# A change to a kernel

A Trainium2 kernel in raw Bass. Each change is traced through the code before it is run; then its result is given, and at the end why.

## The inputs

From the reference program:

~~~python
D_MODEL = 1024
BATCH = 1
SEQ = 256
DEPTH = 2
DEC_BATCH = 8
DEC_SEQ = 8
PAST_LEN = 2048
PAGE_SIZE = 128
MIX_WIDTH = D_MODEL
SGU_HEADS = 4
SGU_WIDTH = MIX_WIDTH // 2
SGU_HEAD_DIM = SGU_WIDTH // SGU_HEADS
CHUNK = 128
POOL_WINDOWS = (2, 4, 8, 16)
POOL_GROUPS = len(POOL_WINDOWS)
POOL_WIDTH = MIX_WIDTH - SGU_WIDTH
POOL_GROUP_DIM = POOL_WIDTH // POOL_GROUPS
POOL_BUF = max(POOL_WINDOWS) - 1
IN_WIDTH = 2 * SGU_WIDTH + POOL_WIDTH
D_FF = 7 * D_MODEL // 2
N_EXPERTS = 8
TOP_K = 2
N_DENSE = (DEPTH + 1) // 2
N_MOE = DEPTH // 2
EPS = 1e-6
kernel_name = 'hybrid_sgu_pool_adaln_decoder_step'
_drawn_inputs = setup_inputs
def setup_inputs(seed: int = 0) -> dict:
    key = jax.random.key(seed)
    ks = jax.random.split(key, 32)
    f32 = jnp.float32
    nrm = lambda k, shape, s: jax.random.normal(k, shape, f32) * s
    gain = lambda k, shape: 1.0 + nrm(k, shape, 0.02)
    return {
        'x_prompt': nrm(ks[0], (BATCH, SEQ, D_MODEL), 1.0),
        'x_sample': nrm(ks[1], (DEC_BATCH, DEC_SEQ, D_MODEL), 1.0),
        'state_pool': nrm(ks[2], (DEPTH, DEC_BATCH, POOL_BUF, POOL_WIDTH), 1.0),
        'c_prompt': nrm(ks[3], (BATCH, D_MODEL), 1.0),
        'c_sample': nrm(ks[4], (DEC_BATCH, D_MODEL), 1.0),
        'norm1_g': gain(ks[5], (DEPTH, D_MODEL)),
        'norm2_g': gain(ks[6], (DEPTH, D_MODEL)),
        'ada_w': nrm(ks[7], (DEPTH, D_MODEL, 6 * D_MODEL), 0.5 * D_MODEL ** -0.5),
        'ada_b': nrm(ks[8], (DEPTH, 6 * D_MODEL), 0.02),
        'w_in': nrm(ks[9], (DEPTH, D_MODEL, IN_WIDTH), D_MODEL ** -0.5),
        'v_norm_g': gain(ks[10], (DEPTH, SGU_WIDTH)),
        'v_norm_b': nrm(ks[11], (DEPTH, SGU_WIDTH), 0.02),
        'sgu_w': nrm(ks[12], (DEPTH, SGU_HEADS, CHUNK, CHUNK), CHUNK ** -0.5),
        'sgu_b': 1.0 + nrm(ks[13], (DEPTH, SGU_HEADS, CHUNK), 0.1),
        'pool_w': nrm(ks[14], (DEPTH, POOL_GROUPS, POOL_GROUP_DIM, POOL_GROUP_DIM), POOL_GROUP_DIM ** -0.5),
        'pool_scale': 1.0 + nrm(ks[15], (DEPTH, POOL_WIDTH), 0.1),
        'branch_a_g': gain(ks[16], (DEPTH, SGU_WIDTH)),
        'branch_b_g': gain(ks[17], (DEPTH, POOL_WIDTH)),
        'w_out': nrm(ks[18], (DEPTH, MIX_WIDTH, D_MODEL), MIX_WIDTH ** -0.5),
        'ffn_w1': nrm(ks[19], (N_DENSE, D_MODEL, D_FF), D_MODEL ** -0.5),
        'ffn_w3': nrm(ks[20], (N_DENSE, D_MODEL, D_FF), D_MODEL ** -0.5),
        'ffn_w2': nrm(ks[21], (N_DENSE, D_FF, D_MODEL), D_FF ** -0.5),
        'router_w': nrm(ks[22], (N_MOE, D_MODEL, N_EXPERTS), D_MODEL ** -0.5),
        'moe_w1': nrm(ks[23], (N_MOE, N_EXPERTS, D_MODEL, D_FF), D_MODEL ** -0.5),
        'moe_w3': nrm(ks[24], (N_MOE, N_EXPERTS, D_MODEL, D_FF), D_MODEL ** -0.5),
        'moe_w2': nrm(ks[25], (N_MOE, N_EXPERTS, D_FF, D_MODEL), D_FF ** -0.5),
        'final_g': gain(ks[26], (D_MODEL,)),
    }
def setup_inputs(seed=0):
    import zlib
    import numpy as np
    out = dict(_drawn_inputs(seed))
    spreads = {}
    factors = {'norm2_g': 3.449,
     'v_norm_g': 2.907,
     'v_norm_b': 2.82,
     'branch_a_g': 6.145,
     'branch_b_g': 6.316,
     'final_g': 2.777}
    for name, (base, spread) in spreads.items():
        noise = np.random.default_rng([zlib.crc32(name.encode()), seed]).standard_normal(out[name].shape)
        drawn = base * np.exp(spread * noise) if base else spread * noise
        out[name] = __import__('jax').numpy.asarray(drawn.astype(out[name].dtype))
    for name, factor in factors.items():
        out[name] = (out[name] * factor).astype(out[name].dtype)
    return out
~~~

## The kernel

This version passes the check below. Parts that the changes do not touch are left out, as marked.

~~~python
from contextlib import ExitStack
import numpy as np
import concourse.bass as bass
import concourse.mybir as mybir
F32 = mybir.dt.float32
F32R = mybir.dt.float32r
I32 = mybir.dt.int32
U32 = mybir.dt.uint32
ALU = mybir.AluOpType
ACT = mybir.ActivationFunctionType
AX = mybir.AxisListType
P = 128
D = 1024
KD = D // P
DEPTH = 2
NP_TOK = 256
NSEQ = 8
TS = 8
NS_TOK = NSEQ * TS
T = NP_TOK + NS_TOK
# ... lines 21 to 23 left out
ROWS = 1 + NSEQ
NMOD = 6 * KD
QROWS = 32
H = 4
HALF = 512
BUF = 15
WIN = (2, 4, 8, 16)
BIAS_ROW = 96
PADP = 16
DFF = 3584
B = 512
KB = B // P
# ... lines 36 to 38 left out
NV = 84
R_N1, R_N2, R_ADAB, R_PS, R_AG, R_BG, R_FG = 0, 8, 16, 64, 68, 72, 76
RAW = 6
SPL = 3
# ... lines 43 to 67 stand in the diff
S_IN = [START_S["in", l] for l in range(DEPTH)]
S_OUT = [START_S["out", l] for l in range(DEPTH)]
U_FFN, S_FFN = START["ffn", 0], START_S["ffn", 0]
# ... lines 71 to 87 left out
def write_program(nc, ctx, d, o):
# ... lines 89 to 102 left out
    modrow = sb("modrow", [P, B])
    cT = sb("cT", [P, KD, QROWS])
    fold = sb("fold", [P, ROWS])
    vec = sb("vec", [P, DEPTH, NV])
# ... lines 107 to 113 left out
    pw = sb("pw", [P, H, P])
# ... lines 115 to 163 left out
    (h_hi, h_lo, g_hi, g_lo), (ht_hi, ht_lo, xs_hi, xs_lo, gt_hi, gt_lo, sel) = views(
        "split", F32R,
        [(KD, T), (KD, T), (KB, T), (KB, T)],
        [(NBLK, D), (NBLK, D), (KD, P), (KD, P), (KB, P), (KB, P), (NBLK, P)])
    ((_, xtok, gw_raw, gs_raw, buf_raw), (uT, v_gelu, v_norm, wa, wb, wsa, wsb), (facc, _, silu_t),
     (_, _, e_silu, e_g, e_y, gat, gat1, gatT, oh, chosen, rank, over1, posn, tmpe)) = views(
# ... lines 170 to 176 left out
    g_f = silu_t
    yb = v_gelu.rearrange("p a b -> p (a b)")[:, 0:H * T].rearrange("p (a b) -> p a b", b=T)
# ... lines 179 to 184 left out
    ps = ctx.enter_context(nc.psum_tensor("ps", [P, 8, 512], F32))
    raw_in = [sem(f"raw_in{i}") for i in range(RAW)]
    hi_ready = sem("hi_ready")
    lo_ready = sem("lo_ready")
    split_used = sem("split_used")
    plain_used = sem("plain_used")
# ... lines 191 to 207 left out
    row_out = sem("row_out")
    row_tr = sem("row_tr")
    mod_add = sem("mod_add")
    x_cp = sem("x_cp")
    x_new = sem("x_new")
# ... lines 213 to 219 left out
    u_out = sem("u_out")
    v_out = sem("v_out")
# ... lines 222 to 224 left out
    v_done = sem("v_done")
    win_s = sem("win_s")
    d_done = sem("d_done")
    gate_mm = sem("gate_mm")
    ya_done = sem("ya_done")
    pool_mm = sem("pool_mm")
    yb_done = sem("yb_done")
    st_tr = sem("st_tr")
    st_cp = sem("st_cp")
# ... lines 234 to 237 left out
    f_hi = sem("f_hi")
    f_lo = sem("f_lo")
    f_add = sem("f_add")
# ... lines 241 to 264 left out
    mixed = sem("mixed")
# ... lines 266 to 275 left out
    def wblock(w, r, c):
        return w[r * B:(r + 1) * B, c * B:(c + 1) * B].rearrange("(k p) n -> p k n", p=P)
# ... lines 278 to 280 left out
    def dyn_units(w1, w3, w2, s):
        def blk(w, r):
            return w[r * B:(r + 1) * B, bass.ts(s, B)].rearrange("(k p) n -> p k n", p=P)
        down = w2[bass.ts(s - 1, B), :]
# ... lines 285 to 287 left out
    def _(sp):
        def load(u, src):
            if u >= RAW:
                plain, n = KIND[u - RAW]
                sp.wait_ge(plain_used if plain else lo_ready, n + 1)
            sp.dma_start(raw[:, u % RAW], src).then_inc(raw_in[u % RAW], 16)
        def load_ada(blocks):
# ... lines 295 to 317 stand in the diff
                slot = (U_FFN + 4 + j) % RAW
# ... lines 319 to 328 stand in the diff
                n = i * N_FFN + (S_MOE + j - RAW + 1)
                sp.wait_ge(lo_ready, n if s is None else n + s * 6)
                slot = (U_MOE + j) % RAW
                sp.dma_start(raw[:, slot], src).then_inc(raw_in[slot], 16)
            for j, src in enumerate(step_units(*w, 0)):
                put(j, src)
            with sp.Fori(1, NSTEP) as s:
                for j, src in enumerate(dyn_units(*w, s)):
# ... lines 337 to 343 stand in the diff
        n_items = sp.value_load(table[0:1, EXTRA_MAX:EXTRA_MAX + 1], min_val=E, max_val=E + EXTRA_MAX)
        with sp.If(n_items > E):
            with sp.Fori(E, n_items) as i:
# ... lines 347 to 349 left out
        for b in range(NBLK):
            n = BLK[b]
            sp.wait_ge(fin_cp, b + 1)
            dst = o[0][0, b * P:(b + 1) * P, :] if b < 2 else o[1].rearrange("b t d -> (b t) d")
            sp.dma_start(dst, xtok[0:n, b, :]).then_inc(y_stored, 16)
        sp.wait_ge(y_stored, 16 * NBLK)
        sp.wait_ge(stored, 16 * DEPTH * 3)
        sp.wait_ge(v_stored, 16 * DEPTH * 2)
    @block.gpsimd
    def _(gp):
# ... lines 360 to 364 left out
        def load_layer(l):
            gp.dma_start(pw[:], d['pool_w'][l].rearrange("g c e -> c g e")).then_inc(layer_in, 16)
# ... lines 367 to 370 left out
        g.memset(cT[:], 0.0).then_inc(c_zero, 1)
# ... lines 372 to 381 left out
        gp.dma_start(buf_raw[0:NSEQ * BUF], d['state_pool'].rearrange("l b r c -> (b r) l c")).then_inc(aux_in, 16)
        load_layer(0)
        for l in range(DEPTH):
            gp.dma_start(o[3][l, :, 0:BUF - TS, :], d['state_pool'][l, :, TS:BUF, :]).then_inc(stored, 16)
# ... lines 386 to 394 left out
        g.affine_select(out=gs[:], in_=gs[:], compare_op=ALU.is_ge, fill=0.0, base=P - NS_TOK,
                        pattern=[[0, DEPTH * H], [1, NS_TOK]], channel_multiplier=-1).then_inc(masked, 1)
        for l in range(DEPTH):
# ... lines 398 to 407 left out
            gp.wait_ge(v_done, l + 1)
            gp.dma_start(o[4][l, 0], v_norm[:, 1, :]).then_inc(v_stored, 16)
            gp.dma_start(o[5][l].rearrange("b t c -> (b t) c"), v_norm[NS_TOK:P, 2, :]).then_inc(v_stored, 16)
            gp.wait_ge(st_cp, l + 1)
            gp.dma_start(o[2][l, 0], pst[NS_TOK:NS_TOK + BUF]).then_inc(stored, 16)
            gp.dma_start(o[3][l, :, BUF - TS:, :], pst[0:NS_TOK]).then_inc(stored, 16)
            if l + 1 < DEPTH:
                gp.wait_ge(gate_mm, l + 1)
                gp.wait_ge(pool_mm, H * (l + 1))
                load_layer(l + 1)
    @block.scalar
    def _(act):
        a = nc.scalar
        cur = [0]
        def hi(s, n=None):
# ... lines 423 to 426 left out
            a.activation(w_hi[:, s % SPL], raw[:, u % RAW], ACT.Copy).then_inc(hi_ready, 1)
        def hi_loop(u0, s0, j, t, per):
            act.wait_ge(raw_in[(u0 + j) % RAW], t * 16 + 16 * ((u0 + j) // RAW + 1))
            act.wait_ge(split_used, per + (s0 + j - SPL + 1))
            a.activation(w_hi[:, (s0 + j) % SPL], raw[:, (u0 + j) % RAW], ACT.Copy).then_inc(hi_ready, 1)
        def hi_to(s):
            while cur[0] < s:
                hi(cur[0])
                cur[0] += 1
        act.dma_start(crow[0:1, :], d['c_prompt']).then_inc(c_in, 16)
        act.dma_start(crow[1:ROWS, :], d['c_sample']).then_inc(c_in, 16)
# ... lines 438 to 450 left out
        def ada(l, c):
            n = BLOCK[l, c]
# ... lines 453 to 465 stand in the diff
                    act.wait_ge(x_cp, k + 2)
                a.activation(sq[:, k:k + 2, :], x[:, k:k + 2, :], ACT.Square).then_inc(sq_ready, 1)
            std(4 * l + 3 * which, 0, D)
        def norm_affine(l, which):
            n = 2 * l + which
            if n == 2:
                hi_to(S_IN[l] + 2)
            for b in range(KD // 2 + 1):
                if b < KD // 2:
                    act.wait_ge(scaled, 4 * n + b + 1)
                    for k in (2 * b, 2 * b + 1):
                        a.activation(hf[:, k, 0:NP_TOK], hf[:, k, 0:NP_TOK], ACT.Identity,
                                     scale=gain[:, l, which, k, 0:1],
                                     bias=mod[:, l, 3 * KD * which + k, 0:1]).then_inc(affine, 1)
                if b >= 1 and n < 3:
                    act.wait_ge(affine, 8 * n + 2 * b)
# ... lines 482 to 498 stand in the diff
                a.activation(sp_[:, l, gi, :, BUF:], ps[:, gi, NP_TOK:T].rearrange("p (b t) -> p b t", t=TS),
                             ACT.Copy)
            a.activation(sps[:, :, 0:NS_TOK], ps[:, 0:H, NP_TOK:T], ACT.Copy)
            a.activation(sps[:, :, NS_TOK:], ps[:, 0:H, NP_TOK - BUF:NP_TOK], ACT.Copy).then_inc(p_out, 1)
# ... lines 503 to 505 left out
            a.activation(pst[0:NEWROWS], ps[0:NEWROWS, 4, :], ACT.Copy).then_inc(st_cp, 1)
        def mix_hi(l, k0, n_mix):
            for k in range(0, H, 2):
# ... lines 509 to 540 stand in the diff
        act.wait_ge(zeroed, 1)
        norm_std(0, 0)
        for key in FIRST_MOD[:-1]:
            ada(*key)
        hi_to(S_IN[0] + 2)
        ada(*FIRST_MOD[-1])
# ... lines 547 to 565 stand in the diff
        hi_to(s0 + 6)
        ffn_hi(s0 + 4, 1)
        u1, s1 = U_FFN + 4, S_FFN + 4
        with act.Fori(1, NSTEP - 1) as s:
# ... lines 570 to 572 left out
            act.wait_ge(f_lo, s)
            ffn_silu(t * 6 + (s1 + 2))
            for j in range(4, 8):
                hi_loop(u1, s1, j, t, t * 6)
            ffn_hi(t * 6 + (s1 + 6), s + 1)
        cur[0] = s1 + 6 * 5 + 2
# ... lines 579 to 590 stand in the diff
        for b in range(NBLK):
            n = BLK[b]
            act.wait_ge(tok_tr, b + 1)
            a.activation(ht_hi[0:n, b, :], ps[0:n, 2 + 2 * b:4 + 2 * b, :].rearrange("p a c -> p (a c)"),
                         ACT.Copy).then_inc(tok_hi, 1)
        act.wait_ge(top_done, 1)
        a.activation(etop[:], dtop[:], ACT.Exp).then_inc(exp_done, 1)
        def gather_out(n):
# ... lines 599 to 601 left out
            a.activation(xs_hi[:], ps[:, 5:7, :].rearrange("p a (b c) -> p (a b) c", c=P), ACT.Copy).then_inc(xhi, 1)
# ... lines 603 to 606 left out
        with act.Fori(0, n_items) as i:
# ... lines 608 to 611 left out
            def e_silu_step(s):
                act.wait_ge(split_used, i * N_FFN + (S_MOE + 2) if s is None else i * N_FFN + s * 6 + (S_MOE - 2 + 2))
                act.wait_ge(e_mu, i * NSTEP + 1 if s is None else i * NSTEP + s + 1)
                a.activation(e_silu[:], ps[:, 0, :], ACT.Silu).then_inc(e_si, 1)
            def gt_split(n):
                act.wait_ge(e_tr, n)
                a.activation(gt_hi[:], ps[:, 2, :].rearrange("p (a b) -> p a b", b=P), ACT.Copy).then_inc(e_hi, 1)
            e_up(0)
            e_up(1)
            act.wait_ge(split_used, i * N_FFN + S_MOE)
            act.wait_ge(scat_add, i * KD + 1)
            a.activation(e_y[:], ps[:, 3:5, :].rearrange("p a c -> p (a c)"), ACT.Copy).then_inc(y_cp, 1)
# ... lines 624 to 639 left out
            a.activation(gatT[:], ps[:, 1, 0:T], ACT.Copy).then_inc(gat_cp, 1)
        act.wait_ge(split_used, n_items * N_FFN + S_MOE)
        a.activation(e_y[:], ps[:, 3:5, :].rearrange("p a c -> p (a c)"), ACT.Copy).then_inc(y_end, 1)
        for k in range(0, KD, 2):
            act.wait_ge(x_new, 12 + k // 2 + 1)
            a.activation(sq[:, k:k + 2, :], x[:, k:k + 2, :], ACT.Square).then_inc(sq_ready, 1)
        std(8, 0, D)
        act.wait_ge(v_stored, 32 * DEPTH)
        for b in range(NBLK):
            n = BLK[b]
            act.wait_ge(fin_tr, b + 1)
            a.activation(xtok[0:n, b, :], ps[0:n, 2 + 2 * b:4 + 2 * b, :].rearrange("p a c -> p (a c)"),
                         ACT.Copy).then_inc(fin_cp, 1)
    @block.vector
    def _(ve):
        v = nc.vector
        steps = [0]
        cur = [0]
# ... lines 658 to 661 left out
        def lo(s):
            u = U_OF_SPLIT[s]
            ve.wait_ge(hi_ready, s + 1)
            v.tensor_tensor(w_lo[:, s % SPL], raw[:, u % RAW], w_hi[:, s % SPL].bitcast(F32),
                            ALU.subtract).then_inc(lo_ready, 1)
        def lo_loop(u0, s0, j, per):
            ve.wait_ge(hi_ready, per + (s0 + j + 1))
            v.tensor_tensor(w_lo[:, (s0 + j) % SPL], raw[:, (u0 + j) % RAW], w_hi[:, (s0 + j) % SPL].bitcast(F32),
                            ALU.subtract).then_inc(lo_ready, 1)
        def lo_to(s):
            while cur[0] < s:
                lo(cur[0])
                cur[0] += 1
# ... lines 675 to 679 left out
        v.tensor_copy(cT[:, :, 0:ROWS],
                      ps[:, 0, 0:KD * ROWS].rearrange("p (k r) -> p k r", r=ROWS)).then_inc(prep_cp, 1)
        ve.wait_ge(prep_tr, 2)
        v.tensor_copy(vec[:], ps[:, 1, 0:DEPTH * NV].rearrange("p (l n) -> p l n", n=NV)).then_inc(prep_cp, 1)
# ... lines 684 to 691 left out
        for l in range(DEPTH):
            ve.wait_ge(prep_tr, 13 + l)
            v.tensor_copy(sp_[:, l, :, :, 0:BUF],
                          ps[:, 4, 0:H * NSEQ * BUF].rearrange("p (g b r) -> p g b r", g=H, r=BUF)).then_inc(prep_cp, 1)
        ve.wait_ge(const, 1)
        ve.wait_ge(zeroed, 1)
        for gi, w in enumerate(WIN):
            ins = v.tensor_scalar(first[:, gi, :], iota[:, 0:PADP], 1.0, float(w), ALU.add, ALU.min)
        step(ins)
        step(v.reciprocal(rcnt[:], first[:]))
# ... lines 702 to 708 stand in the diff
            ve.wait_ge(mod_add, BLOCK[l, 6 * which + 3] + 1)
            r = (R_N1, R_N2)[which]
# ... lines 711 to 720 left out
        def norm(l, which):
            n = 2 * l + which
            if n:
                norm_rstd(l, which)
            def scale_pair(b):
                k = 2 * b
                if n:
                    norm_scale(k)
                smp_v = hf[:, k:k + 2, NP_TOK:T].rearrange("p k (b t) -> p k b t", t=TS)
                gn = gain[:, l, which, k:k + 2, 1:ROWS].unsqueeze(3).to_broadcast([P, 2, NSEQ, TS])
                sh = mod[:, l, 3 * KD * which + k:3 * KD * which + k + 2, 1:ROWS].unsqueeze(3).to_broadcast(
                    [P, 2, NSEQ, TS])
                step(v.tensor_tensor(smp_v, smp_v, gn, ALU.mult))
                v.tensor_tensor(smp_v, smp_v, sh, ALU.add).then_inc(scaled, 1)
            for b in range(KD // 2 + 1):
                if b < KD // 2:
                    scale_pair(b)
                if n == 2 and b == 0:
                    lo_to(S_IN[l] + 2)
                if b >= 1 and n < 3:
                    k = 2 * b - 2
                    ve.wait_ge(hhi, 4 * n + b)
                    ve.wait_ge(scaled, 4 * n + b)
# ... lines 744 to 751 stand in the diff
            for j in range(NBLK * H):
                ins = v.bn_stats(v_stat[:, j, :], v_gelu[:, j // H, (j % H) * P:(j % H + 1) * P])
            step(ins)
# ... lines 755 to 761 stand in the diff
            step(v.reciprocal(v_rstd[:], v_std[:]))
            for j in range(NBLK * H):
                cols = slice((j % H) * P, (j % H + 1) * P)
                ins = v.tensor_scalar(v_norm[:, j // H, cols], v_gelu[:, j // H, cols], v_mv[:, j, 0:1],
                                      v_rstd[:, j:j + 1], ALU.subtract, ALU.mult)
            step(ins)
            step(v.tensor_tensor(v_norm[:], v_norm[:], vng[:].unsqueeze(1).to_broadcast([P, NBLK, HALF]),
# ... lines 769 to 774 stand in the diff
            for j, w in enumerate(WIN):
                dst, half, lo_ = (wb if j % 2 else wa), w // 2, PADP - (16 - w)
                step(v.tensor_tensor(dst[:, j:, lo_:n], src[:, j:, lo_:n], src[:, j:, lo_ - half:n - half], ALU.add))
                src = dst
            ve.wait_ge(win_s, l + 1)
            for j, w in enumerate(WIN):
                ws, wss = (wa, wsa) if j % 2 == 0 else (wb, wsb)
                dj, djs = (wb, wsb) if j % 2 == 0 else (wa, wsa)
                v.scalar_tensor_tensor(out=dj[:, j, 2 * PADP:], in0=ws[:, j, 2 * PADP:], scalar=1.0 / w,
                                       in1=pp[:, j, 2 * PADP:], op0=ALU.mult, op1=ALU.subtract)
                v.scalar_tensor_tensor(out=djs[:, j, :, BUF:], in0=wss[:, j, :, BUF:], scalar=1.0 / w,
                                       in1=sp_[:, l, j, :, BUF:], op0=ALU.mult, op1=ALU.subtract)
                ins = v.tensor_tensor(first[:, j, :], ws[:, j, PADP:2 * PADP], rcnt[:, j, :], ALU.mult)
            step(ins)
            for j in range(H):
# ... lines 790 to 796 stand in the diff
                ins = v.scalar_tensor_tensor(out=hf[:, k0 + k, :], in0=src[:, k, :],
                                             scalar=vec[:, l, row + k:row + k + 1], in1=rstd[:],
# ... lines 799 to 823 stand in the diff
            for q in range(2):
                v.scalar_tensor_tensor(out=x[:, k + q, 0:NP_TOK], in0=src[:, q, 0:NP_TOK], scalar=gt[:, q, 0:1],
                                       in1=x[:, k + q, 0:NP_TOK], op0=ALU.mult, op1=ALU.add)
            if pairs[0]:
                ve.wait_ge(x_new, pairs[0])
            step(v.tensor_tensor(smp[:].rearrange("p k (b t) -> p k b t", t=TS),
                                 src[:, :, NP_TOK:T].rearrange("p k (b t) -> p k b t", t=TS),
                                 gt[:, :, 1:ROWS].unsqueeze(3).to_broadcast([P, 2, NSEQ, TS]), ALU.mult))
            v.tensor_tensor(x[:, k:k + 2, NP_TOK:T], x[:, k:k + 2, NP_TOK:T], smp[:], ALU.add).then_inc(x_new, 1)
            pairs[0] += 1
# ... lines 834 to 840 stand in the diff
        norm_rstd(0, 0)
        for k in range(0, KD, 2):
            norm_scale(k)
        for key in FIRST_MOD[:-1]:
# ... lines 845 to 848 left out
        norm(0, 0)
        project_in(0)
# ... lines 851 to 877 stand in the diff
        ffn_lo(1)
        with ve.Fori(1, NSTEP - 1) as s:
            per = (s - 1) * 6
# ... lines 881 to 906 stand in the diff
        v.memset(gatT[:], 0.0)
        v.memset(facc[:], 0.0)
# ... lines 909 to 929 left out
        for b in range(NBLK):
            n = BLK[b]
            ve.wait_ge(tok_hi, b + 1)
            v.tensor_tensor(ht_lo[0:n, b, :], ps[0:n, 2 + 2 * b:4 + 2 * b, :].rearrange("p a c -> p (a c)"),
                            ht_hi[0:n, b, :].bitcast(F32), ALU.subtract).then_inc(tok_lo, 1)
# ... lines 935 to 986 left out
        with ve.Fori(0, n_items) as i:
            def e_lo_unit(j, s=None):
                lo_loop(U_MOE, S_MOE, j, i * N_FFN if s is None else i * N_FFN + s * 6)
            def e_mul(s):
                if s is None:
                    ve.wait_ge(split_used, i * N_FFN + (S_MOE + 4))
                    ve.wait_ge(e_si, i * NSTEP + 1)
                else:
                    ve.wait_ge(split_used, i * N_FFN + s * 6 + (S_MOE - 2 + 4))
                    ve.wait_ge(e_si, i * NSTEP + s + 1)
                v.tensor_tensor(e_g[:], e_silu[:], ps[:, 1, :], ALU.mult).then_inc(e_mu, 1)
            def gt_split(n):
                ve.wait_ge(e_hi, n)
                v.tensor_tensor(gt_lo[:], ps[:, 2, :].rearrange("p (a b) -> p a b", b=P),
                                gt_hi[:].bitcast(F32), ALU.subtract).then_inc(e_lo, 1)
            for j in range(3):
                e_lo_unit(j)
            for k in range(KD):
                ve.wait_ge(scat, i * KD + k + 1)
                v.tensor_tensor(facc[:, k, :], facc[:, k, :], ps[:, 5 + k % 3, 0:T], ALU.add).then_inc(scat_add, 1)
# ... lines 1007 to 1046 left out
    def _(pe):
        t_ = nc.tensor
# ... lines 1049 to 1062 left out
        for k in range(KD):
# ... lines 1064 to 1067 left out
                ins = t_.transpose(ps[:, 2 + k % 2, b * P:b * P + n], xtok[0:n, b, k * P:(k + 1) * P],
                                   ident[0:n, 0:n])
# ... lines 1070 to 1082 stand in the diff
            n = BLOCK[l, c]
            pe.wait_ge(row_out, n + 1)
            if n >= 1:
                pe.wait_ge(mod_add, n)
# ... lines 1087 to 1093 stand in the diff
            for key in blocks:
                ada(*key)
                if before:
                    ada_tr(*before)
                before = key
            return before
        def sum_squares(n_sq, k0, k1, bank):
            for k in range(k0, k1):
                if k % 2 == 0:
                    pe.wait_ge(sq_ready, n_sq + (k - k0) // 2 + 1)
# ... lines 1104 to 1132 left out
        def unit(s):
            pe.wait_ge(lo_ready, s + 1)
            return w_hi[:, s % SPL], w_lo[:, s % SPL]
# ... lines 1136 to 1144 stand in the diff
                        if c == 0:
                            pe.wait_ge(h_ready, 12 * l + kk // 2 + 1)
                        if c == 1:
# ... lines 1148 to 1151 left out
                        else:
                            for m in range(4):
                                mc = slice(m * P, (m + 1) * P)
# ... lines 1155 to 1159 left out
        def state_rows(l):
            pe.wait_ge(p_out, 2 * (l + 1))
            pe.wait_ge(v_out, l + 1)
# ... lines 1163 to 1165 left out
        def mix_gate(l):
            pe.wait_ge(masked, 1)
            pe.wait_ge(v_done, l + 1)
            pe.wait_ge(layer_in, 64 * (l + 1))
            for h in range(H):
# ... lines 1171 to 1177 left out
                t_.matmul(ps[:, h, tk], v_norm[NS_TOK:P, 2, hc], gs[NS_TOK:P, l, h, :], start=True, stop=False)
                ins = t_.matmul(ps[:, h, tk], bias_one,
# ... lines 1180 to 1212 stand in the diff
                        for m in range(4):
                            mc = slice(m * P, (m + 1) * P)
                            out = ps[:, 4 * c + m, 0:T]
                            t_.matmul(out, wh[:, k, mc], h_hi[:, kk, 0:T], start=(kk == 0), stop=False)
                            t_.matmul(out, wh[:, k, mc], h_lo[:, kk, 0:T], start=False, stop=False)
                            ins = t_.matmul(out, wl[:, k, mc], h_hi[:, kk, 0:T], start=False, stop=(kk == KD - 1))
# ... lines 1219 to 1229 stand in the diff
                for m in range(4):
                    mc = slice(m * P, (m + 1) * P)
                    out = ps[:, bank0 + m, 0:T]
                    t_.matmul(out, wh[:, k, mc], h_hi[:, kk, 0:T], start=(kk == 0), stop=False)
# ... lines 1234 to 1247 stand in the diff
            sl = (S_FFN + 4 + j) % SPL
            return w_hi[:, sl], w_lo[:, sl]
# ... lines 1250 to 1252 left out
        def ffn_down(s):
            pe.wait_ge(f_lo, s)
        with pe.Fori(1, NSTEP) as s:
            per = (s - 1) * 6
            for j in range(4):
                if j == 0:
                    pe.wait_ge(f_add, s * 2 - 1)
# ... lines 1260 to 1266 stand in the diff
            down(*ffn_unit(4, per), 0)
            pe.wait_ge(f_mul, s + 1)
# ... lines 1269 to 1282 stand in the diff
        pe.wait_ge(scaled, 16)
        pe.wait_ge(affine, 32)
# ... lines 1285 to 1321 left out
        with pe.Fori(0, n_items) as i:
            def e_unit(j, s=None):
                k = i * N_FFN if s is None else i * N_FFN + s * 6
                pe.wait_ge(lo_ready, k + (S_MOE + j + 1))
# ... lines 1326 to 1402 left out
~~~

## The check

Each version is built for the chip and then run in the instruction-level simulator with its race detector on. The run must end, and the outputs must be finite and agree with the reference within bounds. A version can fail by a data race, a semaphore race, a deadlock, NaN or inf, wrong values, a read of memory that it has not written, or a refusal by the build. The simulator fills memory that was never written with NaN and refuses most reads of bytes that still belong to an earlier tile.

## Change 1, to the kernel above

~~~diff
--- before.py
+++ after.py
@@ -43,25 +43,41 @@
 EXTRA_MAX = 4
 N_IN, N_OUT, N_FFN = 6, 4, 6 * NSTEP
 FIRST_MOD = [(0, c) for c in range(4)]
-MIXER_MOD = ([(0, c) for c in range(4, 12)], [(1, c) for c in range(6, 12)])
-NORM_MOD = {1: [(1, c) for c in range(4)], 2: [(1, 4), (1, 5)]}
-PARTS = [("ada", FIRST_MOD), ("in", 0), ("ada", MIXER_MOD[0]), ("out", 0), ("ada", NORM_MOD[1]), ("ffn", 0),
-         ("ada", NORM_MOD[2]), ("in", 1), ("ada", MIXER_MOD[1]), ("out", 1)]
+IN_MOD = [[(l, c) for c in range(4, 10)] for l in range(DEPTH)]
+GATE_MOD = [[(l, 10), (l, 11)] for l in range(DEPTH)]
+NEXT_MOD = [(1, c) for c in range(4)]
+def mixer_parts(l):
+    parts = []
+    for j in range(N_IN):
+        parts += [("in", l, 1), ("ada", IN_MOD[l][j:j + 1])]
+    parts += [("out", l, 3), ("ada", GATE_MOD[l])]
+    return parts
+PARTS = ([("ada", FIRST_MOD)] + mixer_parts(0) + [("ada", NEXT_MOD[0:1]), ("out", 0, 1), ("ada", NEXT_MOD[1:]),
+         ("ffn", 0, N_FFN)] + mixer_parts(1) + [("out", 1, 1)])
 KIND = []
 BLOCK = {}
 START, START_S = {}, {}
 n_plain = n_split = 0
-for part, what in PARTS:
-    if part == "ada":
-        for key in what:
+for part in PARTS:
+    if part[0] == "ada":
+        for key in part[1]:
             BLOCK[key] = n_plain // 2
             KIND += [(True, n_plain), (True, n_plain + 1)]
             n_plain += 2
     else:
-        START[part, what], START_S[part, what] = len(KIND), n_split
-        for _ in range({"in": N_IN, "out": N_OUT, "ffn": N_FFN}[part]):
+        START.setdefault(part[0:2], len(KIND))
+        START_S.setdefault(part[0:2], n_split)
+        for _ in range(part[2]):
             KIND.append((False, n_split))
             n_split += 1
+ROW_BANK = {n: 6 + n % 2 for n in range(n_plain // 2)}
+FOLD_BANK = {n: 5 for n in range(n_plain // 2)}
+for l in range(DEPTH):
+    for key in IN_MOD[l]:
+        ROW_BANK[BLOCK[key]] = 7
+    for key in IN_MOD[l][1:3]:
+        FOLD_BANK[BLOCK[key]] = 0
+ROW_BANK[BLOCK[NEXT_MOD[1]]] = 7
 U_OF_PLAIN = [u for u, (plain, _) in enumerate(KIND) if plain]
 U_OF_SPLIT = [u for u, (plain, _) in enumerate(KIND) if not plain]
 U_MOE, S_MOE = len(KIND), n_split
@@ -295,23 +311,26 @@
             for l, c in blocks:
                 for r in range(2):
                     load(U_OF_PLAIN[2 * BLOCK[l, c] + r], wblock(d['ada_w'][l], r, c))
-        def load_in(l):
-            for c in range(3):
-                for r in range(2):
-                    load(U_OF_SPLIT[S_IN[l] + 2 * c + r], wblock(d['w_in'][l], r, c))
-        def load_out(l):
-            for c in range(2):
-                for r in range(2):
-                    load(U_OF_SPLIT[S_OUT[l] + 2 * c + r], wblock(d['w_out'][l], r, c))
+        def load_in(l, j):
+            load(U_OF_SPLIT[S_IN[l] + j], wblock(d['w_in'][l], j % 2, j // 2))
+        def load_out(l, j):
+            load(U_OF_SPLIT[S_OUT[l] + j], wblock(d['w_out'][l], j % 2, j // 2))
+        def load_mixer(l):
+            for j in range(N_IN):
+                load_in(l, j)
+                load_ada(IN_MOD[l][j:j + 1])
+            for j in range(3):
+                load_out(l, j)
+            load_ada(GATE_MOD[l])
         load_ada(FIRST_MOD)
-        load_in(0)
-        load_ada(MIXER_MOD[0])
-        load_out(0)
-        load_ada(NORM_MOD[1])
+        load_mixer(0)
+        load_ada(NEXT_MOD[0:1])
+        load_out(0, 3)
+        load_ada(NEXT_MOD[1:])
         w = (d['ffn_w1'][0], d['ffn_w3'][0], d['ffn_w2'][0])
         for j, src in enumerate(step_units(*w, 0)):
             load(U_FFN + j, src)
-        sp.wait_ge(plain_used, 2 * BLOCK[NORM_MOD[1][-1]] + 2)
+        sp.wait_ge(plain_used, 2 * BLOCK[NEXT_MOD[-1]] + 2)
         with sp.Fori(1, NSTEP) as s:
             for j, src in enumerate(dyn_units(*w, s)):
                 sp.wait_ge(lo_ready, s * 6 + (S_FFN + 4 - 6 + j - RAW + 1))
@@ -319,10 +338,8 @@
                 sp.dma_start(raw[:, slot], src).then_inc(raw_in[slot], 16)
         for j, src in enumerate(step_units(*w, NSTEP)):
             load(U_FFN + 4 + 6 * (NSTEP - 1) + j, src)
-        load_ada(NORM_MOD[2])
-        load_in(1)
-        load_ada(MIXER_MOD[1])
-        load_out(1)
+        load_mixer(1)
+        load_out(1, 3)
         def load_item(i, e):
             w = (d['moe_w1'][0, e], d['moe_w3'][0, e], d['moe_w2'][0, e])
             def put(j, src, s=None):
@@ -337,7 +354,8 @@
                     put(4 - 6 + j, src, s)
             for j, src in enumerate(step_units(*w, NSTEP)):
                 put(4 + 6 * (NSTEP - 1) + j, src)
-        sp.wait_ge(plain_used, 2 * BLOCK[MIXER_MOD[1][-1]] + 2)
+        sp.wait_ge(plain_used, 2 * BLOCK[GATE_MOD[1][-1]] + 2)
+        sp.wait_ge(lo_ready, S_MOE)
         with sp.Fori(0, E) as e:
             load_item(e, e)
         sp.wait_ge(routed, 1)
@@ -453,13 +471,15 @@
             act.wait_ge(plain_used, 2 * n + 2)
             if n >= 1:
                 act.wait_ge(row_tr, n)
-            a.activation(modrow[:], ps[:, 6 + n % 2, :], ACT.Copy).then_inc(row_out, 1)
+            a.activation(modrow[:], ps[:, ROW_BANK[n], :], ACT.Copy).then_inc(row_out, 1)
         def std(n, bank, width):
             act.wait_ge(ssum, n + 1)
             a.activation(stdt[:], ps[:, bank, 0:T], ACT.Sqrt, scale=1.0 / width, bias=eps[:]).then_inc(std_ready, 1)
         def norm_std(l, which):
             n = 2 * l + which
             for k in range(0, KD, 2):
+                if n == 1 and k == 4:
+                    hi_to(S_FFN + 2)
                 if n:
                     act.wait_ge(x_new, 4 * (n - 1) + k // 2 + 1)
                 else:
@@ -482,17 +502,23 @@
                     a.activation(h_hi[:, 2 * b - 2:2 * b, 0:T], hf[:, 2 * b - 2:2 * b, :], ACT.Copy).then_inc(hhi, 1)
         def project_in(l):
             s = S_IN[l]
-            hi_to(s + 3)
+            f = IN_MOD[l]
+            hi_to(s + 4)
+            ada(*f[0])
             act.wait_ge(split_used, s + 2)
             if l:
                 act.wait_ge(h_ready, 12 * l)
             a.activation(uT[:], ps[:, 0:H, 0:T], ACT.Gelu_apprx_tanh).then_inc(u_out, 1)
             hi_to(s + 5)
+            ada(*f[1])
+            hi_to(s + 6)
+            ada(*f[2])
             act.wait_ge(split_used, s + 4)
             a.activation(v_gelu[:], ps[:, 4:4 + NBLK, :], ACT.Gelu_apprx_tanh).then_inc(v_out, 1)
-            hi_to(s + 6)
+            ada(*f[3])
             act.wait_ge(v_var, l + 1)
             a.activation(v_std[:], v_mv[:, :, 1], ACT.Sqrt, bias=eps[:]).then_inc(v_sd, 1)
+            ada(*f[4])
             act.wait_ge(split_used, s + 6)
             a.activation(pp[:, :, PADP:], ps[:, 0:H, 0:NP_TOK], ACT.Copy).then_inc(p_out, 1)
             for gi in range(H):
@@ -509,32 +535,34 @@
                 act.wait_ge(mixed, n_mix + k // 2 + 1)
                 a.activation(h_hi[:, k0 + k:k0 + k + 2, 0:T], hf[:, k0 + k:k0 + k + 2, :], ACT.Copy).then_inc(mixed_hi, 1)
         def mixer(l):
-            f = MIXER_MOD[l]
+            ada(*IN_MOD[l][5])
+            hi_to(S_OUT[l] + 3)
+            def yb_copy(gi):
+                act.wait_ge(pool_mm, H * l + gi + 1)
+                a.activation(yb[:, gi, :], ps[:, 4, 0:T], ACT.Copy,
+                             scale=vec[:, l, R_PS + gi:R_PS + gi + 1]).then_inc(yb_done, 1)
+            yb_copy(0)
+            ada(*GATE_MOD[l][0])
+            yb_copy(1)
             act.wait_ge(ya_done, l + 1)
             for k in range(0, H, 2):
                 a.activation(sq[:, k:k + 2, :], uT[:, k:k + 2, :], ACT.Square).then_inc(sq_ready, 1)
-            ada(*f[0])
             std(4 * l + 1, 0, HALF)
-            mix_hi(l, 0, 4 * l)
-            ada(*f[1])
-            ada(*f[2])
-            act.wait_ge(v_done, l + 1)
-            for gi in range(H):
-                act.wait_ge(pool_mm, H * l + gi + 1)
-                a.activation(yb[:, gi, :], ps[:, 4, 0:T], ACT.Copy,
-                             scale=vec[:, l, R_PS + gi:R_PS + gi + 1]).then_inc(yb_done, 1)
+            yb_copy(2)
+            ada(*GATE_MOD[l][1])
+            yb_copy(3)
             for k in range(0, H, 2):
                 act.wait_ge(yb_done, H * l + k + 2)
                 a.activation(sq[:, H + k:H + k + 2, :], yb[:, k:k + 2, :], ACT.Square).then_inc(sq_ready, 1)
-            ada(*f[3])
+            act.wait_ge(mixed, 4 * l + 1)
+            if l == 0:
+                ada(*NEXT_MOD[0])
             std(4 * l + 2, 4, HALF)
+            mix_hi(l, 0, 4 * l)
             mix_hi(l, H, 4 * l + 2)
-            for key in f[4:-2]:
-                ada(*key)
-            hi_to(S_OUT[l] + 2)
-            for key in f[-2:]:
-                ada(*key)
             hi_to(S_OUT[l] + N_OUT)
+            if l == 0:
+                ada(*NEXT_MOD[1])
         def norm(l, which):
             norm_std(l, which)
             norm_affine(l, which)
@@ -547,19 +575,17 @@
         norm_affine(0, 0)
         project_in(0)
         mixer(0)
-        norm(0, 1)
-        for key in NORM_MOD[1][:-2]:
+        norm_std(0, 1)
+        for key in NEXT_MOD[2:]:
             ada(*key)
-        hi_to(S_FFN + 2)
-        for key in NORM_MOD[1][-2:]:
-            ada(*key)
+        norm_affine(0, 1)
         def ffn_silu(used):
             act.wait_ge(split_used, used)
             a.activation(silu_t[:], ps[:, 0:KB, 0:T], ACT.Silu).then_inc(f_silu, 1)
-        def ffn_hi(used, mul):
+        def ffn_hi(used, mul, out=g_hi):
             act.wait_ge(split_used, used)
             act.wait_ge(f_mul, mul)
-            a.activation(g_hi[:], g_f[:], ACT.Copy).then_inc(f_hi, 1)
+            a.activation(out[:, 0:KB, :], g_f[:], ACT.Copy).then_inc(f_hi, 1)
         s0 = S_FFN
         hi_to(s0 + 4)
         ffn_silu(s0 + 2)
@@ -579,12 +605,10 @@
         hi_to(cur[0] + 2)
         act.wait_ge(f_lo, 6)
         ffn_silu(s1 + 32)
-        hi_to(cur[0] + 2)
-        hi_to(cur[0] + 2)
-        ffn_hi(s1 + 36, 7)
+        hi_to(cur[0] + 3)
+        ffn_hi(s1 + 34, 7, h_hi)
+        hi_to(cur[0] + 1)
         norm(1, 0)
-        for key in NORM_MOD[2]:
-            ada(*key)
         project_in(1)
         mixer(1)
         norm(1, 1)
@@ -702,7 +726,7 @@
         def ada_add(l, c):
             ve.wait_ge(row_tr, BLOCK[l, c] + 1)
             v.tensor_tensor(mod[:, l, 4 * c:4 * c + 4, :],
-                            ps[:, 5, 0:4 * ROWS].rearrange("p (m r) -> p m r", r=ROWS),
+                            ps[:, FOLD_BANK[BLOCK[l, c]], 0:4 * ROWS].rearrange("p (m r) -> p m r", r=ROWS),
                             vec[:, l, R_ADAB + 4 * c:R_ADAB + 4 * c + 4].unsqueeze(2).to_broadcast([P, 4, ROWS]),
                             ALU.add).then_inc(mod_add, 1)
         def ada_gain(l, which):
@@ -744,8 +768,13 @@
                     v.tensor_tensor(h_lo[:, k:k + 2, 0:T], hf[:, k:k + 2, :], h_hi[:, k:k + 2, 0:T].bitcast(F32),
                                     ALU.subtract).then_inc(h_ready, 1)
         def project_in(l):
-            s = S_IN[l]
+            s, f = S_IN[l], IN_MOD[l]
+            lo_to(s + 4)
+            ada_add(*f[0])
             lo_to(s + 5)
+            ada_add(*f[1])
+            lo_to(s + 6)
+            ada_add(*f[2])
             ve.wait_ge(v_out, l + 1)
             if l:
                 ve.wait_ge(v_stored, 32 * l)
@@ -755,7 +784,6 @@
             for j in range(NBLK * H):
                 ins = v.bn_aggr(v_mv[:, j, :], v_stat[:, j, :])
             ins.then_inc(v_var, 1)
-            lo_to(s + 6)
             ve.wait_ge(v_sd, l + 1)
             ve.wait_ge(layer_in, 64 * (l + 1))
             ve.wait_ge(v_var, l + 1)
@@ -769,6 +797,8 @@
                                  ALU.mult))
             v.tensor_tensor(v_norm[:], v_norm[:], vnb[:].unsqueeze(1).to_broadcast([P, NBLK, HALF]),
                             ALU.add).then_inc(v_done, 1)
+            ada_add(*f[3])
+            ada_add(*f[4])
         def pooled(l):
             ve.wait_ge(p_out, 2 * (l + 1))
             n, src = PADP + NP_TOK, pp
@@ -790,7 +820,7 @@
                 dj = wb if j % 2 == 0 else wa
                 ins = v.tensor_tensor(dj[:, j, PADP:2 * PADP], first[:, j, :], pp[:, j, PADP:2 * PADP], ALU.subtract)
             ins.then_inc(d_done, 1)
-        def branch(l, n_std, src, k0, row, n_mix):
+        def branch_scale(l, n_std, src, k0, row):
             ve.wait_ge(std_ready, n_std)
             step(v.reciprocal(rstd[:], stdt[:]))
             for k in range(H):
@@ -799,25 +829,27 @@
                                              op0=ALU.mult, op1=ALU.mult)
                 if k % 2:
                     ins.then_inc(mixed, 1)
+        def branch_lo(k0, n_mix):
             for k in range(0, H, 2):
                 ve.wait_ge(mixed_hi, n_mix + k // 2 + 1)
                 v.tensor_tensor(h_lo[:, k0 + k:k0 + k + 2, 0:T], hf[:, k0 + k:k0 + k + 2, :],
                                 h_hi[:, k0 + k:k0 + k + 2, 0:T].bitcast(F32), ALU.subtract).then_inc(h_ready, 1)
         def mixer(l):
-            f = MIXER_MOD[l]
+            pooled(l)
+            lo_to(S_OUT[l] + 2)
             ve.wait_ge(gate_mm, l + 1)
             v.tensor_tensor(uT[:], uT[:], ps[:, 0:H, 0:T], ALU.mult).then_inc(ya_done, 1)
-            pooled(l)
-            branch(l, 4 * l + 2, uT, 0, R_AG, 4 * l)
-            ada_add(*f[0])
-            ada_add(*f[1])
-            branch(l, 4 * l + 3, yb, H, R_BG, 4 * l + 2)
-            for key in f[2:-2]:
+            ada_add(*IN_MOD[l][5])
+            lo_to(S_OUT[l] + 3)
+            branch_scale(l, 4 * l + 2, uT, 0, R_AG)
+            for key in GATE_MOD[l]:
                 ada_add(*key)
-            lo_to(S_OUT[l] + 2)
-            for key in f[-2:]:
-                ada_add(*key)
+            branch_scale(l, 4 * l + 3, yb, H, R_BG)
+            branch_lo(0, 4 * l)
+            branch_lo(H, 4 * l + 2)
             ada_gain(l, 1)
+            if l == 0:
+                ada_add(*NEXT_MOD[0])
         pairs = [0]
         def residual(l, mod_chunk, k, src):
             gt = mod[:, l, mod_chunk + k:mod_chunk + k + 2, :]
@@ -834,7 +866,11 @@
         def project_out(l):
             s = S_OUT[l]
             lo_to(s + 4)
+            if l == 0:
+                ada_add(*NEXT_MOD[1])
             for c in range(2):
+                if c and l == 0:
+                    lo_to(S_FFN + 2)
                 ve.wait_ge(split_used, s + 2 * c + 2)
                 for m in (0, 2):
                     residual(l, 2 * KD, 4 * c + m, ps[:, 4 * c + m:4 * c + m + 2, :])
@@ -851,27 +887,24 @@
         mixer(0)
         project_out(0)
         norm(0, 1)
-        for key in NORM_MOD[1][:-2]:
-            ada_add(*key)
-        lo_to(S_FFN + 2)
-        for key in NORM_MOD[1][-2:]:
+        for key in NEXT_MOD[2:]:
             ada_add(*key)
         ada_gain(1, 0)
         def ffn_mul(used, n):
             ve.wait_ge(split_used, used)
             ve.wait_ge(f_silu, n)
             v.tensor_tensor(g_f[:], silu_t[:], ps[:, KB:2 * KB, 0:T], ALU.mult).then_inc(f_mul, 1)
-        def ffn_lo(n):
+        def ffn_lo(n, hi_=g_hi, out=g_lo):
             ve.wait_ge(f_hi, n)
             ve.wait_ge(f_mul, n)
-            v.tensor_tensor(g_lo[:], g_f[:], g_hi[:].bitcast(F32), ALU.subtract).then_inc(f_lo, 1)
+            v.tensor_tensor(out[:, 0:KB, :], g_f[:], hi_[:, 0:KB, :].bitcast(F32), ALU.subtract).then_inc(f_lo, 1)
         def ffn_add(c, used, own):
             ve.wait_ge(split_used, used)
             ve.wait_ge(f_add, own)
             half = facc[:, 4 * c:4 * c + 4, :]
             v.tensor_tensor(half, half, ps[:, 4 * c:4 * c + 4, 0:T], ALU.add).then_inc(f_add, 1)
         s0, s1, u1 = S_FFN, S_FFN + 4, U_FFN + 4
-        v.memset(facc[:], 0.0).then_inc(f_add, 1)
+        v.memset(facc[:], 0.0).then_inc(f_add, 2)
         lo_to(s0 + 4)
         ffn_mul(s0 + 4, 1)
         lo_to(s0 + 6)
@@ -881,26 +914,28 @@
             for j in range(2, 6):
                 lo_loop(u1, s1, j, per)
             ffn_mul(per + (s1 + 4), s + 1)
-            ffn_add(0, per + (s1 + 5), s * 2 - 1)
             lo_loop(u1, s1, 6, per)
+            ffn_add(0, per + (s1 + 5), s * 2)
             lo_loop(u1, s1, 7, per)
-            ffn_add(1, per + (s1 + 6), s * 2)
+            ffn_add(1, per + (s1 + 6), s * 2 + 1)
             ffn_lo(s + 1)
         cur[0] = s1 + 6 * 5 + 2
         lo_to(cur[0] + 4)
         ffn_mul(s1 + 34, 7)
-        ffn_add(0, s1 + 35, 11)
-        ffn_add(1, s1 + 36, 12)
-        lo_to(cur[0] + 2)
-        ffn_lo(7)
-        ffn_add(0, s1 + 37, 13)
-        ffn_add(1, s1 + 38, 14)
+        lo_to(cur[0] + 1)
+        ffn_lo(7, h_hi, h_lo)
+        ffn_add(0, s1 + 35, 12)
+        lo_to(cur[0] + 1)
+        ffn_add(1, s1 + 36, 13)
+        ffn_add(0, s1 + 37, 14)
         ve.wait_ge(f_add, 15)
-        for k in range(0, KD, 2):
+        for k in range(0, KB, 2):
+            residual(0, 5 * KD, k, facc[:, k:k + 2, :])
+        ffn_add(1, s1 + 38, 15)
+        ve.wait_ge(f_add, 16)
+        for k in range(KB, KD, 2):
             residual(0, 5 * KD, k, facc[:, k:k + 2, :])
         norm(1, 0)
-        for key in NORM_MOD[2]:
-            ada_add(*key)
         project_in(1)
         mixer(1)
         project_out(1)
@@ -1070,13 +1105,13 @@
             ins.then_inc(prep_tr, 1)
         def ada(l, c):
             n = BLOCK[l, c]
-            if n >= 2:
-                pe.wait_ge(row_out, n - 1)
+            if n >= 1:
+                pe.wait_ge(row_out, n if ROW_BANK[n] == ROW_BANK[n - 1] or n == 1 else n - 1)
             for r in range(2):
                 u = U_OF_PLAIN[2 * n + r]
                 pe.wait_ge(raw_in[u % RAW], 16 * (u // RAW + 1))
                 for k in range(KB):
-                    ins = t_.matmul(ps[QROWS * k:QROWS * (k + 1), 6 + n % 2, :], cT[:, r * KB + k, :],
+                    ins = t_.matmul(ps[QROWS * k:QROWS * (k + 1), ROW_BANK[n], :], cT[:, r * KB + k, :],
                                     raw[:, u % RAW, k, :], start=(r == 0), stop=(r == 1))
                 ins.then_inc(plain_used, 1)
         def ada_tr(l, c):
@@ -1087,7 +1122,7 @@
             else:
                 pe.wait_ge(fold_ready, 1)
             for m in range(4):
-                ins = t_.matmul(ps[:, 5, m * ROWS:(m + 1) * ROWS], modrow[:, m * P:(m + 1) * P], fold[:],
+                ins = t_.matmul(ps[:, FOLD_BANK[n], m * ROWS:(m + 1) * ROWS], modrow[:, m * P:(m + 1) * P], fold[:],
                                 start=True, stop=True)
             ins.then_inc(row_tr, 1)
         def ada_run(blocks, before=None):
@@ -1136,9 +1171,18 @@
         def project_in(l):
             s = S_IN[l]
             for c in range(3):
-                if c == 2:
-                    pe.wait_ge(u_out, l + 1)
                 for r in range(2):
+                    j = 2 * c + r
+                    if j == 3:
+                        pe.wait_ge(u_out, l + 1)
+                    if j == 5:
+                        pe.wait_ge(v_out, l + 1)
+                    if j >= 2:
+                        ada_tr(*IN_MOD[l][j - 2])
+                    if j >= 1:
+                        ada(*IN_MOD[l][j - 1])
+                    if j in (2, 4):
+                        pe.wait_ge(mod_add, BLOCK[IN_MOD[l][j - 2]] + 1)
                     wh, wl = unit(s + 2 * c + r)
                     for k in range(KB):
                         kk = r * KB + k
@@ -1180,33 +1224,47 @@
                                 g_bias[:, h, 0:TS].unsqueeze(1).to_broadcast([1, NSEQ, TS]),
                                 start=False, stop=True)
             ins.then_inc(gate_mm, 1)
-        def mix_pool(l):
-            pe.wait_ge(d_done, l + 1)
-            pe.wait_ge(st_cp, l + 1)
-            for gi in range(H):
-                if gi:
-                    pe.wait_ge(yb_done, H * l + gi)
-                dj, djs = (wb, wsb) if gi % 2 == 0 else (wa, wsa)
-                t_.matmul(ps[:, 4, 0:NP_TOK], pw[:, gi, :], dj[:, gi, PADP:], start=True, stop=True)
-                t_.matmul(ps[:, 4, NP_TOK:T], pw[:, gi, :], djs[:, gi, :, BUF:], start=True,
-                          stop=True).then_inc(pool_mm, 1)
+        def mix_pool(l, gi):
+            if gi:
+                pe.wait_ge(yb_done, H * l + gi)
+            else:
+                pe.wait_ge(d_done, l + 1)
+                pe.wait_ge(st_cp, l + 1)
+            dj, djs = (wb, wsb) if gi % 2 == 0 else (wa, wsa)
+            t_.matmul(ps[:, 4, 0:NP_TOK], pw[:, gi, :], dj[:, gi, PADP:], start=True, stop=True)
+            t_.matmul(ps[:, 4, NP_TOK:T], pw[:, gi, :], djs[:, gi, :, BUF:], start=True,
+                      stop=True).then_inc(pool_mm, 1)
         def mixer(l):
-            f = MIXER_MOD[l]
+            ada_tr(*IN_MOD[l][4])
+            ada(*IN_MOD[l][5])
             state_rows(l)
             mix_gate(l)
-            ada(*f[0])
+            mix_pool(l, 0)
+            ada_tr(*IN_MOD[l][5])
+            ada(*GATE_MOD[l][0])
+            mix_pool(l, 1)
             pe.wait_ge(ya_done, l + 1)
             sum_squares(12 * l + 4, 0, H, 0)
-            last = ada_run(f[1:3], f[0])
-            mix_pool(l)
-            last = ada_run(f[3:4], last)
+            mix_pool(l, 2)
+            ada_tr(*GATE_MOD[l][0])
+            ada(*GATE_MOD[l][1])
+            mix_pool(l, 3)
+            ada_tr(*GATE_MOD[l][1])
+            if l == 0:
+                ada(*NEXT_MOD[0])
             sum_squares(12 * l + 6, H, KD, 4)
-            ada_tr(*ada_run(f[4:], last))
+            if l == 0:
+                ada_tr(*NEXT_MOD[0])
         def project_out(l):
             s = S_OUT[l]
             for c in range(2):
                 for r in range(2):
                     wh, wl = unit(s + 2 * c + r)
+                    if l == 0 and (c, r) == (0, 1):
+                        ada(*NEXT_MOD[1])
+                    if l == 0 and (c, r) == (1, 0):
+                        ada_tr(*NEXT_MOD[1])
+                        pe.wait_ge(mod_add, BLOCK[NEXT_MOD[1]] + 1)
                     pe.wait_ge(h_ready, 12 * l + 4 + 2 * (r + 1))
                     for k in range(KB):
                         kk = r * KB + k
@@ -1219,11 +1277,12 @@
                     ins.then_inc(split_used, 1)
         project_in(0)
         mixer(0)
-        pe.wait_ge(mod_add, BLOCK[MIXER_MOD[0][-1]] + 1)
+        pe.wait_ge(mod_add, BLOCK[NEXT_MOD[0]] + 1)
         project_out(0)
         sum_squares(8, 0, KD, 0)
-        ada_tr(*ada_run(NORM_MOD[1]))
-        pe.wait_ge(mod_add, BLOCK[NORM_MOD[1][-1]] + 1)
+        pe.wait_ge(x_new, 4)
+        ada_tr(*ada_run(NEXT_MOD[2:]))
+        pe.wait_ge(mod_add, BLOCK[NEXT_MOD[-1]] + 1)
         def up(wh, wl, r, bank0):
             for k in range(KB):
                 kk = r * KB + k
@@ -1234,14 +1293,14 @@
                     t_.matmul(out, wh[:, k, mc], h_lo[:, kk, 0:T], start=False, stop=False)
                     ins = t_.matmul(out, wl[:, k, mc], h_hi[:, kk, 0:T], start=False, stop=(kk == KD - 1))
             ins.then_inc(split_used, 1)
-        def down(wh, wl, bank0):
+        def down(wh, wl, bank0, gh=g_hi, gl=g_lo):
             for k in range(KB):
                 for m in range(4):
                     mc = slice(m * P, (m + 1) * P)
                     out = ps[:, bank0 + m, 0:T]
-                    t_.matmul(out, wh[:, k, mc], g_hi[:, k, :], start=(k == 0), stop=False)
-                    t_.matmul(out, wh[:, k, mc], g_lo[:, k, :], start=False, stop=False)
-                    ins = t_.matmul(out, wl[:, k, mc], g_hi[:, k, :], start=False, stop=(k == KB - 1))
+                    t_.matmul(out, wh[:, k, mc], gh[:, k, :], start=(k == 0), stop=False)
+                    t_.matmul(out, wh[:, k, mc], gl[:, k, :], start=False, stop=False)
+                    ins = t_.matmul(out, wl[:, k, mc], gh[:, k, :], start=False, stop=(k == KB - 1))
             ins.then_inc(split_used, 1)
         def ffn_unit(j, per):
             pe.wait_ge(lo_ready, per + (S_FFN + 4 + j + 1))
@@ -1260,7 +1319,7 @@
                     pe.wait_ge(f_silu, s)
                 if j == 2:
                     pe.wait_ge(f_mul, s)
-                    pe.wait_ge(f_add, s * 2 - 1)
+                    pe.wait_ge(f_add, s * 2)
                 up(*ffn_unit(j, per), j % 2, 4 * (j // 2))
             ffn_down(s)
             pe.wait_ge(f_silu, s + 1)
@@ -1269,14 +1328,13 @@
             down(*ffn_unit(5, per), 4)
         pe.wait_ge(f_add, 13)
         pe.wait_ge(f_lo, 7)
-        down(*unit(S_FFN + 40), 0)
-        down(*unit(S_FFN + 41), 4)
+        down(*unit(S_FFN + 40), 0, h_hi, h_lo)
+        pe.wait_ge(f_add, 14)
+        down(*unit(S_FFN + 41), 4, h_hi, h_lo)
         sum_squares(12, 0, KD, 0)
-        ada_tr(*ada_run(NORM_MOD[2]))
-        pe.wait_ge(mod_add, BLOCK[NORM_MOD[2][-1]] + 1)
         project_in(1)
         mixer(1)
-        pe.wait_ge(mod_add, BLOCK[MIXER_MOD[1][-1]] + 1)
+        pe.wait_ge(mod_add, BLOCK[GATE_MOD[1][-1]] + 1)
         project_out(1)
         sum_squares(20, 0, KD, 0)
         pe.wait_ge(rw_in, 16)
~~~

### Trace

1. Diff in order.
 - Constants: units and mod blocks are reinterleaved; new `ROW_BANK` and `FOLD_BANK` pick PSUM banks 6/7 and 5/0.
 - SP: `load_in(l, j)`, `load_out(l, j)`, `load_mixer`; changed `plain_used` waits; an added `lo_ready, S_MOE`.
 - ACT: `ada` reads `ROW_BANK`; `norm_std` pulls in two FFN splits; `project_in`, `mixer` and the FFN tail are reordered; the `v_done` wait goes.
 - DVE: `FOLD_BANK`; `branch` splits into `branch_scale` and `branch_lo`; `pooled` moves ahead of the gate product; `f_add` starts at 2; the last gate half goes to `h_hi`/`h_lo`.
 - PE: matching reorder, new `row_out`, `mod_add`, `x_new` and `f_add` waits.

2. Block numbers. FIRST 0-3, IN 4-9, GATE 10-11, NEXT 12-15; layer 1 IN 16-21, GATE 22-23. Rows 4-9 and 16-21 use bank 7; others use 6+n%2. Folds 5, 6, 17, 18 use bank 0; the rest use bank 5.

3. Can a row overwrite an uncopied row? `pe.wait_ge(row_out, n if ROW_BANK[n] == ROW_BANK[n - 1] or n == 1 else n - 1)`. For n=4 the wait is 4, so row 3 (bank 7) is copied. For n=10 (bank 6) bank 7 holds 9, and bank 6's last row, 2, is long gone. For n=11 the wait is 10, so row 9 is copied. For n=16 it is 16. Closed by that line.

4. Loads, layer 0 mixer, base = in0. in_j sits at base+3j, its block at +1 and +2; out0-2 at 18-20, GATE at 21-24, NEXT0 at 25-26, out3 at 27, NEXT1-3 at 28-33, FFN from 34. Each load waits on the unit six earlier. in3 (+9) waits for lo of in1; the preceding f2 waits for f0 used, which PE does at j=1 before the matmuls. G1b (+24) needs lo of out0, NEXT0 (+25, +26) lo of out1 and out2; DVE's `lo_to(S_OUT[l] + 3)` precedes `branch_scale`. No cycle in the loads.

5. `project_in` on PE, l=0. j=1: row 4. j=2: fold 4 in bank 5, row 5, wait `mod_add` 5, then v into banks 4-6; the fold has been read. j=3: wait `u_out`, fold 5 in bank 0, row 6. j=4: fold 6 in bank 0 after `mod_add` 6, row 7, wait `mod_add` 7, then p into banks 0-3. j=5: wait `v_out`, fold 7 in bank 5, row 8. Each reuse of bank 0 or 5 has a wait in front.

6. Does that order deadlock? ACT: splits through s+3, row 4, gelu u, split s+4, row 5, split s+5, row 6, gelu v, row 7, `v_sd`, row 8. PE's fold 5 needs row_out 6: split s+4 needs split_used s+2, given before j=2. Split s+5 needs s+3, given by j=2, and in5's load needs row 6 done at j=3 ahead of fold 6. DVE adds 4, 5, 6 between splits s+3, s+4, s+5, matching. Row 8 on ACT waits row_tr 8 from PE at j=5 and `v_var` from DVE, which needs v_out and, ahead of it in DVE's order, add 6. Progress is possible.

7. Mixer. PE: fold 8, row 9, state, gate, pool 0, fold 9, row 10, pool 1, sums, pool 2, fold 10, row 11, pool 3, fold 11, row 12, sums, fold 12. ACT: row 9, pool copies 0, row 10, copy 1, squares, std, copy 2, row 11, copy 3, squares, row 12, std. Fold 11 wants mod_add 11: DVE adds block 10 after `branch_scale`, whose std comes from ACT before copy 2. Fold 10 wants add 9, placed after the gate product. The chain closes.

8. The removed `act.wait_ge(v_done, l + 1)`: yb overlays v_gelu. Is the first copy safe? It waits `pool_mm`, incremented after PE passed `v_done` in `mix_gate`. The order survives transitively.

9. `stdt` and `rstd` reuse. The second std waits `mixed, 4 * l + 1`, which follows the stepped reciprocal of stdt. The second reciprocal overwrites rstd, whose last reader, the k=3 instruction, increments only `mixed` 4l+2. Is that reader ordered? DVE then does ada_add(10), whose increment lets PE do fold 11, and DVE waits row_tr 12 for ada_add(11) before the second reciprocal. The Trainium skill states VectorE's queue is strict FIFO, so add 10's completion follows the readers. The round trip orders it.

10. h_hi and h_lo in the mixer: ACT's copies follow its `split_used, s + 6`; DVE's `branch_lo` follows `mixed_hi`. PE waits h_ready 6 and 8 for l=0, from exactly two plus two increments. Bank 4's std read precedes h_ready.

11. `project_out(0)`. Row 13 in bank 7 and fold 13 in bank 5 finish before c=1 writes 4-7, by `mod_add, BLOCK[NEXT_MOD[1]] + 1`. DVE adds 13 after `lo_to(s + 4)`, needing split_used s+1 only. At c=1 DVE waits for two FFN splits; ACT performs them at k=4 after x_new 2, which c=0 residuals give. Those need split_used s+2 and s+3; PE's unit s+2 has its lo. No cycle. Rows 14 and 15 wait `x_new, 4`, so banks 5-7 are drained. ACT rows 14 and 15 precede `norm_affine`; fold 15 waits add 14, after DVE's norm, which ACT does not wait on.

12. FFN counts. memset gives 2; step s adds to 2s+1 and 2s+2. PE step s waits 2s-1 before banks 0-3 and 2s before banks 4-7: s=1 gives 1 and 2; s=3 gives 5 and 6; s=6 gives 11 and 12. After DVE's five trips f_add is 12; the tail's own values 12, 13, 14, 15 agree, ending at 16. Moving lo 6 ahead of add 0 needs split_used s1+4+per only, already waited.

13. Tail: `ffn_hi(s1 + 34, 7, h_hi)` waits for the last up, so PE has finished h_hi; h_lo follows f_mul. PE waits f_add 13, f_lo 7, then 14 before banks 4-7. ACT's split s1+37 needs s1+35, the first down of step 6. norm(1,0) rewrites h_hi after DVE saw split_used s1+38. Residuals on facc 0-3 follow `f_add, 15`.

14. Layer 1: bank 7 for row 16 comes after sum_squares, which needs x_new 8, hence both adds. The last six units are out2, four plain, out3; SP's `plain_used` and `lo_ready, S_MOE` cover them before the MoE slots.

15. Mod consumers: ada_gain(0,1) needs block 9, ada_gain(1,0) block 15; both are added earlier in DVE order. Gate chunks 4-5 and 10-11 precede their residuals.

16. Nothing found fails. The riskiest access is the rstd rewrite, closed by the row_tr round trip; next is fold bank 0, closed by `mod_add` at j=4. Left-out lines leave some doubt. The forecast is a pass.

Verdict before the run: it passes the check (chance of passing: 83 in 100).

### Result

The version passed the check. It also gave the right result on a Trainium2 chip.

## Why change 1 passed

A near version deadlocked:

~~~text
DeadlockException: Deadlock detected!
simulate(): machine quiescent with 51 timeline(s) still parked — deadlock:
  core 0 I-115: parked on SemWait { wait: SyncWait { sync_type: semaphore, id: 107, ant_name: Some("lo_ready"), wait_mode: sem_ge_imm, wait_value: Some(9), wait_reg: None }, receive_overhead_ns: 0 }
  core 0 I-1425: parked on SemWait { wait: SyncWait { sync_type: semaphore, id: 134, ant_name: Some("std_ready"), wait_mode: sem_ge_imm, wait_value: Some(3), wait_reg: None }, receive_overhead_ns: 7 }
[cut]
~~~

From that version to this one:

~~~diff
--- before.py
+++ after.py
@@ -537,5 +537,5 @@
         def mixer(l):
             ada(*IN_MOD[l][5])
-            hi_to(S_OUT[l] + 2)
+            hi_to(S_OUT[l] + 3)
             def yb_copy(gi):
                 act.wait_ge(pool_mm, H * l + gi + 1)
@@ -841,4 +841,5 @@
             v.tensor_tensor(uT[:], uT[:], ps[:, 0:H, 0:T], ALU.mult).then_inc(ya_done, 1)
             ada_add(*IN_MOD[l][5])
+            lo_to(S_OUT[l] + 3)
             branch_scale(l, 4 * l + 2, uT, 0, R_AG)
             for key in GATE_MOD[l]:
~~~

The easiest place to break was the slot ring around NEXT0. Counting from the first `in` unit of layer 0, out2 is unit 20 and NEXT0's second half is unit 26, six later. Its `load` therefore runs `sp.wait_ge(plain_used if plain else lo_ready, n + 1)` with split n = 8, that is `lo_ready` 9. The code's rule is that out2 must be split on ACT and on DVE before either engine blocks on anything that needs NEXT0.

This version does so: ACT runs `hi_to(S_OUT[l] + 3)` before its pool copies, and DVE runs `lo_to(S_OUT[l] + 3)` before its first `branch_scale`.

In the near version ACT split only out0 and out1 there. Out2 was left to `hi_to(S_OUT[l] + N_OUT)`, behind `ada(*NEXT_MOD[0])`, which waits, through PE's row, for that very load. DVE's next split, `lo_to(s + 4)` in `project_out`, came after the second `branch_scale`, which waits `std_ready` 3, and ACT issues that std after the NEXT0 row.

The message shows both ends: a wait on `lo_ready` 9, likely SP's load, and one on `std_ready` 3, likely DVE's. Both lines are needed, since either alone leaves `lo_ready` short of 9: ACT's alone gives out2 no low part, and DVE's alone waits for a high part that ACT has not made (not run).

The trace in hindsight. The forecast was right. Step 4 decided it: it found that unit 26 needs the low part of out2 and named `lo_to(S_OUT[l] + 3)`. It left out ACT's half: the matching `hi_to(S_OUT[l] + 3)` must stand before row 12, and step 7's ACT list skips that line too. Step 16 ranked the rstd rewrite first, but the near run points to the slot ring. Steps 6, 11 and 13 take the `split_used` wait inside `hi` from left-out lines, by analogy with the printed `hi_loop`. The pass settles the doubt about left-out lines for this run, and the separate chip run gave the right result.

To carry over. When weight loads sharing one slot ring are reinterleaved, find for each load the unit six earlier, and check that every engine which must consume that unit does so, in its own order, before it blocks on anything needing the new load.
